# A change to a kernel

A Trainium2 kernel in Tile. Each change is traced through the code before it is run; then its result is given, and at the end why.

## The inputs

From the reference program:

~~~python
D_MODEL = 1024
BATCH = 1
SEQ = 1024
DEPTH = 1
DEC_BATCH = 1
DEC_SEQ = 32
PAST_LEN = 512
CHUNK = 64
D_MIX = D_MODEL
D_CONV = D_MIX // 2
D_RET = D_MIX - D_CONV
N_RET_HEADS = 4
HEAD_DIM = D_RET // N_RET_HEADS
CONV_WIDTH = 31
D_FF = 2816
ROPE_THETA = 10000.0
EPS = 1e-6
D_IN = 2 * D_CONV + 4 * D_RET
kernel_name = "hybrid_conformer_retention_stream_step"
_first_inputs = setup_inputs
_narrow_inputs = setup_inputs
~~~

The reference program's inputs, by name, type and shape:

~~~text
x_prompt: float32 [1, 1024, 1024]
x_sample: float32 [1, 32, 1024]
state_conv: float32 [1, 1, 30, 512]
state_ret: float32 [1, 1, 4, 128, 128]
ffn1_norm_pre: float32 [1, 1024]
ffn1_w_gate: float32 [1, 1024, 2816]
ffn1_w_up: float32 [1, 1024, 2816]
ffn1_w_down: float32 [1, 2816, 1024]
ffn1_norm_post: float32 [1, 1024]
mix_norm_pre: float32 [1, 1024]
w_in: float32 [1, 1024, 3072]
conv_w: float32 [1, 31, 512]
conv_b: float32 [1, 512]
conv_ln_g: float32 [1, 512]
conv_ln_b: float32 [1, 512]
ret_gn_g: float32 [1, 512]
w_out: float32 [1, 1024, 1024]
mix_norm_post: float32 [1, 1024]
ffn2_norm_pre: float32 [1, 1024]
ffn2_w_gate: float32 [1, 1024, 2816]
ffn2_w_up: float32 [1, 1024, 2816]
ffn2_w_down: float32 [1, 2816, 1024]
ffn2_norm_post: float32 [1, 1024]
~~~

## The kernel

This version passes the check below.

~~~python
import heapq
from contextlib import ExitStack
import numpy as np
import concourse.bass as bass
import concourse.tile as tile
from concourse import mybir
from concourse._compat import with_exitstack
F32 = mybir.dt.float32
F32R = mybir.dt.float32r
AF = mybir.ActivationFunctionType
ALU = mybir.AluOpType
P = 128
D = 1024
KD = D // P
FF = 2816
NF = FF // P
TS = 32
TP = 1024
T = TS + TP
PAST = 512
CH = [(0, 416), (416, 384), (800, 256)]
RCH = [[(0, TS), (32, P), (160, P), (288, P)], [(0, P), (128, P), (256, P)], [(0, P), (128, P)]]
GAP = 30
LCH = [(0, 446), (446, 384), (830, 256)]
LGR = [[(0, P), (128, P), (256, P), (384, 62)], RCH[1], RCH[2]]
NCV = 4
CW = 31
H = 4
EPS = 1e-6
GAMMA = [1.0 - 2.0 ** (-5 - h) for h in range(H)]
VEC = {}
_o = 0
for _n, _w in (("f1pre", 8), ("f1post", 8), ("mpre", 8), ("mpost", 8), ("f2pre", 8), ("f2post", 8),
               ("cw", NCV * CW), ("cb", NCV), ("lg", NCV), ("lb", NCV), ("gn", H), ("zc", H), ("ex", H)):
    VEC[_n] = _o
    _o += _w
NVEC = _o
TB = 4
NWL = 7
TAP = 1.5
RT = (3.0, 8.0, 1.0, 4.0)
PN = (11.0, 12.0, 9.0)
GROUPS = [[0, 1], [2, 3], [4, 5, 6], [7, 8, 9], [10, 11, 12], [13, 14, 15], [16, 17, 18], [19, 20, 21]]
@with_exitstack
def layer_kernel(ctx: ExitStack, tc: tile.TileContext, a: dict, o: dict):
    nc = tc.nc
    PS = bass.MemoryType.PSUM
    cst = ctx.enter_context(tc.tile_pool(name="cst", bufs=1))
    wsp = ctx.enter_context(tc.tile_pool(name="wsp", bufs=6))
    raw = ctx.enter_context(tc.tile_pool(name="raw", bufs=2))
    yp = ctx.enter_context(tc.tile_pool(name="yp", bufs=1))
    act = ctx.enter_context(tc.tile_pool(name="act", bufs=17))
    tmp = ctx.enter_context(tc.tile_pool(name="tmp", bufs=2))
    sml = ctx.enter_context(tc.tile_pool(name="sml", bufs=2))
    psm = ctx.enter_context(tc.tile_pool(name="psm", bufs=4, space=PS))
    pss = ctx.enter_context(tc.tile_pool(name="pss", bufs=2, space=PS))
    drm = ctx.enter_context(tc.tile_pool(name="drm", bufs=1, space=bass.MemoryType.DRAM))
    vec = cst.tile([P, NVEC], F32, name="vec")
    idn = cst.tile([P, P], F32, name="idn")
    idh = cst.tile([P, P], F32, name="idh")
    one = cst.tile([P, P], F32, name="one")
    mhalf = cst.tile([P, 4], F32, name="mhalf")
    on512 = cst.tile([P, P], F32, name="on512")
    rcol = [cst.tile([P, 4], F32, name=f"rcol{c}") for c in range(len(CH))]
    rbc = [cst.tile([P, n], F32, name=f"rbc{c}") for c, (_, n) in enumerate(CH)]
    uid = [0]
    def nm(s):
        uid[0] += 1
        return f"{s}_{uid[0]}"
    now = [0.0]
    pend = []
    def later(dt, fn):
        uid[0] += 1
        heapq.heappush(pend, (now[0] + dt, uid[0], fn))
    def advance(dt):
        now[0] += dt
        while pend and pend[0][0] <= now[0]:
            heapq.heappop(pend)[2]()
    def step():
        t, _, fn = heapq.heappop(pend)
        now[0] = max(now[0], t)
        fn()
    def flush():
        while pend:
            step()
    ready = [False] * len(CH)
    waiting = [[] for _ in CH]
    def scaled(c, fn):
        if ready[c]:
            fn()
        else:
            waiting[c].append(fn)
    def col(name, i):
        return vec[:, VEC[name] + i:VEC[name] + i + 1]
    def weight(src, eng=None, pieces=1):
        r = raw.tile([P, KD, P], F32, name=nm("raw"), tag="raw")
        hi = wsp.tile([P, KD, P], F32R, name=nm("whi"), tag="wh")
        lo = wsp.tile([P, KD, P], F32R, name=nm("wlo"), tag="wl")
        s, m = src.rearrange("p (k c) -> p k c", k=KD), KD // pieces
        def piece(i):
            e = slice(i * m, (i + 1) * m)
            nc.sync.dma_start(out=r[:, e], in_=s[:, e])
            nc.scalar.activation(hi[:, e], r[:, e], AF.Copy)
            (eng or nc.gpsimd).tensor_tensor(lo[:, e], r[:, e], hi[:, e], ALU.subtract)
        if pieces > 1:
            return (hi, lo), piece
        piece(0)
        return hi, lo
    def xtile(c, dt, s):
        return act.tile([P, CH[c][1]], dt, name=nm(s), tag=f"x{c}")
    def ttile(n, s, tag="t"):
        return tmp.tile([P, LCH[0][1]], F32, name=nm(s), tag=tag, bufs=TB if tag == "t" else 1 if tag == "dg" else 2)[:, :n]
    def gemm(ps, wx, start=True, stop=True):
        last = len(wx) - 1
        n = ps.shape[1]
        for i, ((wh, wl), (xh, xl)) in enumerate(wx):
            nc.tensor.matmul(ps, wh, xh, start=start and i == 0, stop=False)
            nc.tensor.matmul(ps, wh, xl, start=False, stop=False)
            nc.tensor.matmul(ps, wl, xh, start=False, stop=stop and i == last)
            advance(3 * (n / 2400 + 0.0025))
    def ytile(c, k, s):
        return yp.tile([P, CH[c][1]], F32, name=nm(s), tag=f"y{c}_{k}")
    def proj(c, w, xn, s):
        while len(xn[c]) < KD or None in xn[c]:
            step()
        p = mmt(CH[c][1], s)
        gemm(p, [((w[0][:, k], w[1][:, k]), xn[c][k]) for k in range(KD)])
        return p
    def mmt(n, s):
        return psm.tile([P, 512], F32, name=nm(s), tag="mm")[:, :n]
    def stt(n, s, tag="st"):
        return pss.tile([P, 512], F32, name=nm(s), tag=tag)[:, :n]
    def norm(ss, n, groups, inv, ident, done, rpre=None, rout=None, dt=(1.0, 2.5)):
        def first():
            m = len(groups)
            sp = stt(4, "sp")
            for j, (r0, w) in enumerate(groups):
                e = min(r0 + P, n)
                nc.tensor.matmul(sp[:e - r0, j:j + 1], ss[:, r0:e], one[:, 0:1], start=True, stop=True)
            full = [(P, 0, m)] if min(w for _, w in groups[-1:]) == P else [(P, 0, m - 1), (groups[-1][1], m - 1, m)]
            v = sml.tile([P, 4], F32, name=nm("v"), tag="v")
            r = rout if rout is not None else sml.tile([P, 4], F32, name=nm("r"), tag="r")
            for w, j0, j1 in full:
                vv, ss_, rr = v[:w, j0:j1], sp[:w, j0:j1], r[:w, j0:j1]
                if rpre is not None:
                    rp = rpre[:w, j0:j1]
                    t = sml.tile([P, 4], F32, name=nm("v2"), tag="v2")[:w, j0:j1]
                    nc.vector.tensor_tensor(t, ss_, rp, ALU.mult)
                    nc.vector.tensor_tensor(t, t, rp, ALU.mult)
                    ss_ = t
                nc.vector.tensor_scalar(vv, ss_, inv, EPS, ALU.mult, ALU.add)
                nc.gpsimd.tensor_tensor(rr, vv, mhalf[:w, j0:j1], ALU.pow)
                if rpre is not None:
                    nc.vector.tensor_tensor(rr, rr, rp, ALU.mult)
            dg = ttile(n, "dg", "dg")
            runs = []
            for j, (r0, w) in enumerate(groups):
                if runs and runs[-1][2] == w:
                    runs[-1][3] += 1
                else:
                    runs.append([j, r0, w, 1])
            for j, r0, w, k in runs:
                nc.vector.tensor_tensor(
                    dg[:w, r0:r0 + k * w].rearrange("p (j i) -> p j i", j=k),
                    ident[:w, None, :w].to_broadcast([w, k, w]),
                    r[:w, j:j + k, None].to_broadcast([w, k, w]),
                    ALU.mult,
                )
            def second():
                bc = stt(n, "bc", "op")
                for _, r0, w, k in runs:
                    nc.tensor.matmul(bc[:, r0:r0 + k * w], one[:w, :], dg[:w, r0:r0 + k * w], start=True, stop=True)
                done(bc)
            later(dt[1], second)
        later(dt[0], first)
    def square(s, t, n, pool=False):
        q = ttile(n, "ss", "ss") if s is None else ttile(n, "sq")
        if pool:
            nc.gpsimd.tensor_tensor(q, t, t, ALU.mult)
        else:
            nc.scalar.activation(q, t, AF.Square)
        if s is None:
            s = q
        else:
            nc.vector.tensor_tensor(s, s, q, ALU.add)
        return s
    def split_x(c, xs, g, k):
        hi = xtile(c, F32R, "xh")
        lo = xtile(c, F32R, "xl")
        nc.scalar.activation(hi, xs, AF.Copy, scale=col(g, k))
        nc.vector.scalar_tensor_tensor(lo, xs, col(g, k), hi, ALU.mult, ALU.subtract)
        return hi, lo
    def pre_norm(c, ss, dt=(1.0, 2.5)):
        n = CH[c][1]
        ready[c] = False
        def done(bc):
            nc.scalar.activation(rbc[c], bc, AF.Copy)
            ready[c] = True
            while waiting[c]:
                waiting[c].pop(0)()
        norm(ss, n, RCH[c], 1.0 / D, idn, done, rout=rcol[c], dt=dt)
    def load_x(c, src, ks=range(KD), new=None):
        o0, n = CH[c]
        xs = []
        for k in ks:
            t = new(c, k, "x") if new else xtile(c, F32, "x")
            nc.sync.dma_start(out=t, in_=src[k, :, o0:o0 + n])
            xs.append(t)
        return xs
    def post_norm(c, ss, ys, xs, g, half, dst, gpre, rpre, nxt):
        o0, n = CH[c]
        ready[c] = False
        def done(bc):
            s2 = None
            for k in range(KD):
                nc.vector.scalar_tensor_tensor(ys[k], ys[k], col(g, k), bc, ALU.mult, ALU.mult)
                (nc.vector if gpre is None and k % 2 else nc.gpsimd).tensor_tensor(xs[k], xs[k], ys[k], ALU.add)
                nc.sync.dma_start(out=dst[k, :, o0:o0 + n], in_=xs[k])
                if gpre:
                    nxt[c].append(split_x(c, xs[k], gpre, k))
                    s2 = square(s2, xs[k], n)
            if gpre:
                pre_norm(c, s2, (PN[c], 2.5))
        norm(ss, n, RCH[c], 1.0 / D, idh if half else idn, done, rpre=rpre)
    def glu_unit(c, wg, wu, xn, ffp, out, interleave=False):
        n = CH[c][1]
        if interleave:
            pg, pu = mmt(n, "pg"), mmt(n, "pu")
            for k in range(KD):
                for ps, w in ((pg, wg), (pu, wu)):
                    gemm(ps, [((w[0][:, k], w[1][:, k]), xn[c][k])], k == 0, k == KD - 1)
        else:
            pg = proj(c, wg, xn, "pg")
            pu = proj(c, wu, xn, "pu")
        def finish():
            tg = ttile(n, "tg", "sg")
            nc.vector.tensor_tensor(tg, pg, rbc[c], ALU.mult)
            sg = ttile(n, "sg")
            nc.scalar.activation(sg, tg, AF.Silu)
            h32 = ttile(n, "h32")
            nc.vector.tensor_tensor(h32, sg, pu, ALU.mult)
            hi = ffp.tile([P, n], F32R, name=nm("hh"), tag=f"hh{c}")
            lo = ffp.tile([P, n], F32R, name=nm("hl"), tag=f"hl{c}")
            nc.scalar.activation(hi, h32, AF.Copy)
            nc.vector.tensor_tensor(lo, h32, hi, ALU.subtract)
            out[c] = (hi, lo)
        scaled(c, finish)
    def ffn(xn, wgu, wdn, res, gpost, dst, gpre, ffp, ws=None, order=(0, 1, 2)):
        ys = [[None] * KD for _ in CH]
        nxt = [[] for _ in CH]
        for gi, grp in enumerate(GROUPS):
            hs = {}
            runs = [grp[:2]] + [[f] for f in grp[2:]] if gi == 0 else [[f] for f in grp]
            for run in runs:
                ws = ws or [(weight(wgu[f, 0]), weight(wgu[f, 1])) for f in run]
                for c in order:
                    for f, (wg, wu) in zip(run, ws):
                        glu_unit(c, wg, wu, xn, ffp, hs.setdefault(f, {}), c == order[0] and f == run[0] and order[0] != 0)
                ws, order = None, range(len(CH))
            wd = [weight(wdn[f]) for f in grp]
            last = gi == len(GROUPS) - 1
            if last:
                xs = [load_x(c, res) for c in range(len(CH))]
            for c, (o0, n) in enumerate(CH):
                ss = None
                for k in range(KD):
                    pd = mmt(n, "pd")
                    gemm(pd, [((w[0][:, k], w[1][:, k]), hs[f][c]) for f, w in zip(grp, wd)])
                    if gi == 0:
                        ys[c][k] = ytile(c, k, "y")
                        nc.scalar.activation(ys[c][k], pd, AF.Copy)
                    else:
                        nc.vector.tensor_tensor(ys[c][k], ys[c][k], pd, ALU.add)
                    if last:
                        ss = square(ss, ys[c][k], n)
                if last:
                    post_norm(c, ss, ys[c], xs[c], gpost, True, dst, gpre, rcol[c], nxt)
        return nxt
    def mixer(xn, mx):
        W = CW - 1 + TS + CW - 1 + TP
        msk = mx.tile([P, P], F32, name="msk")
        nc.sync.dma_start(out=msk, in_=a["msk"])
        cos, sin = [], []
        for c, (o0, n) in enumerate(CH):
            for lst, k, x in ((cos, 4, "cos"), (sin, 5, "sin")):
                t = ytile(c, k, x)
                nc.sync.dma_start(out=t, in_=a[x][:, o0:o0 + n])
                lst.append(t)
        rv = mx.tile([P, len(CH), 4, H], F32, name="rv")
        ut = []
        for i in range(NCV):
            u = mx.tile([P, W], F32, name=nm("u"), tag="uc", bufs=5)
            nc.sync.dma_start(out=u[:, 0:CW - 1], in_=a["sconv"][:, i, :])
            nc.gpsimd.memset(u[:, CW - 1 + TS:2 * (CW - 1) + TS], 0.0)
            ut.append(u)
        def glu(c, i, pb, pa):
            o0, n = CH[c]
            tb = ttile(n, "tb", "sg")
            nc.vector.tensor_tensor(tb, pb, rbc[c], ALU.mult)
            sg = ttile(n, "sgm")
            nc.scalar.activation(sg, tb, AF.Sigmoid)
            ta = ttile(n, "ta")
            nc.vector.tensor_tensor(ta, pa, rbc[c], ALU.mult)
            u = ut[i]
            if c == 0:
                nc.gpsimd.tensor_tensor(u[:, CW - 1:CW - 1 + TS], sg[:, :TS], ta[:, :TS], ALU.mult)
                nc.gpsimd.tensor_tensor(u[:, 2 * (CW - 1) + TS:2 * (CW - 1) + n], sg[:, TS:], ta[:, TS:], ALU.mult)
            else:
                nc.gpsimd.tensor_tensor(u[:, 2 * (CW - 1) + o0:2 * (CW - 1) + o0 + n], sg, ta, ALU.mult)
        for i0 in (0, 2):
            pair = [(i, weight(a["wb"][i]), weight(a["wa"][i])) for i in (i0, i0 + 1)]
            for c, (o0, n) in enumerate(CH):
                for i, wb, wa in pair:
                    pb = proj(c, wb, xn, "pb")
                    pa = proj(c, wa, xn, "pa")
                    scaled(c, lambda c=c, i=i, pb=pb, pa=pa: glu(c, i, pb, pa))
            if i0 == 0:
                for c, (o0, n) in enumerate(CH):
                    nc.gpsimd.tensor_tensor(cos[c], cos[c], rbc[c], ALU.mult)
                    nc.gpsimd.tensor_tensor(sin[c], sin[c], rbc[c], ALU.mult)
                    for j, (_, L) in enumerate(RCH[c]):
                        nc.vector.tensor_scalar(rv[:L, c, j], vec[:L, VEC["zc"]:VEC["zc"] + H], rcol[c][:L, j:j + 1], None, ALU.mult)
        cv = []
        def conv():
            for i in range(NCV):
                u = ut[i]
                nc.sync.dma_start(out=o["convs"][:, i, :], in_=u[:, TS:TS + CW - 1])
                nc.sync.dma_start(out=o["convp"][:, i, :], in_=u[:, W - (CW - 1):])
                cc = mx.tile([P, W], F32, name=nm("cv"), tag="uc", bufs=5)[:, :W - (CW - 1)]
                w = VEC["cw"] + i * CW
                m = W - (CW - 1)
                nc.vector.tensor_scalar(cc, u[:, 0:m], vec[:, w:w + 1], col("cb", i), ALU.mult, ALU.add)
                yield
                for j in range(1, CW):
                    nc.vector.scalar_tensor_tensor(cc, u[:, j:j + m], vec[:, w + j:w + j + 1], cc, ALU.mult, ALU.add)
                    yield
                cv.append(cc)
        taps = conv()
        def tap():
            if next(taps, 0) is None:
                later(TAP, tap)
        tap()
        r32 = [[None] * len(CH) for _ in range(H)]
        S = {}
        cr = [[None] * KD for _ in CH]
        def retain(h, c, j, r0, L, t):
            smp = L == TS
            o0 = CH[c][0]
            q, k, v = (t[x][:, r0:r0 + L] for x in "qkv")
            def first():
                kp = stt(P, "kp")
                nc.tensor.transpose(kp[:L], k, idn)
                sp = stt(L, "spp")
                nc.tensor.matmul(sp[:L], k, q, start=True, stop=True)
                kt = sml.tile([P, P], F32, name=nm("kt"), tag="kt")
                nc.scalar.activation(kt[:L], kp[:L], AF.Copy, scale=float(GAMMA[h] ** L))
                vp = stt(P, "vp")
                nc.tensor.transpose(vp[:L], v, idn)
                vt = sml.tile([P, P], F32, name=nm("vt"), tag="vt")
                nc.scalar.activation(vt[:L], vp[:L], AF.Copy, scale=rv[:L, c, j, h:h + 1])
                sm = sml.tile([P, P], F32, name=nm("sm"), tag="sm")
                nc.vector.tensor_tensor(sm[:L, :L], sp[:L], msk[:L, :L], ALU.mult)
                later(RT[0], lambda: second(kt, vt, sm))
            def second(kt, vt, sm):
                if smp:
                    R = sml.tile([P, P], F32, name=nm("st0"), tag="st0", bufs=1)
                    nc.sync.dma_start(out=R, in_=a["sret"][:, h, :])
                else:
                    R = S.get(h)
                up = stt(P, "up")
                nc.tensor.matmul(up, kt[:L], vt[:L], start=True, stop=True)
                op = stt(P, "op", "op")
                nc.tensor.matmul(op[:L], sm[:L, :L], vt[:L], start=True, stop=R is None)
                if R is not None:
                    nc.tensor.matmul(op[:L], q, R, start=False, stop=True)
                Sn = sml.tile([P, P], F32, name=nm("S"), tag="S", bufs=3)
                if R is None:
                    nc.scalar.activation(Sn, up, AF.Copy)
                else:
                    nc.vector.scalar_tensor_tensor(Sn, R, float(GAMMA[h] ** L), up, ALU.mult, ALU.add)
                if smp:
                    nc.sync.dma_start(out=o["rets"][:, h, :], in_=Sn)
                else:
                    S[h] = Sn
                    if o0 + r0 + L == T:
                        nc.sync.dma_start(out=o["retp"][:, h, :], in_=Sn)
                bs = sml.tile([P, 6], F32, name=nm("bs"), tag="bs")
                mv = sml.tile([P, 2], F32, name=nm("mv"), tag="mv")
                nc.vector.bn_stats(bs[:L], op[:L])
                nc.vector.bn_aggr(mv[:L], bs[:L])
                rs = sml.tile([P, 2], F32, name=nm("rs"), tag="rs")
                nc.vector.tensor_scalar(rs[:L, 0:1], mv[:L, 1:2], vec[:L, VEC["ex"] + h:VEC["ex"] + h + 1], None, ALU.add)
                nc.gpsimd.tensor_tensor(rs[:L, 1:2], rs[:L, 0:1], mhalf[:L, 0:1], ALU.pow)
                on = sml.tile([P, P], F32, name=nm("on"), tag="on")
                nc.vector.tensor_scalar(on[:L], op[:L], mv[:L, 0:1], rs[:L, 1:2], ALU.subtract, ALU.mult)
                later(RT[1], lambda: third(on))
            def third(on):
                rp = stt(L, "rp")
                nc.tensor.transpose(rp, on[:L], idn[:L, :L])
                if r32[h][c] is None:
                    r32[h][c] = ytile(c, h, "r32")
                r = r32[h][c][:, r0:r0 + L]
                nc.vector.scalar_tensor_tensor(r, rp, col("gn", h), t["g"][:, r0:r0 + L], ALU.mult, ALU.mult)
                if j == len(RCH[c]) - 1 and h == H - 1:
                    for hh in range(H):
                        n = CH[c][1]
                        hi = xtile(c, F32R, "rh")
                        lo = xtile(c, F32R, "rl")
                        nc.scalar.activation(hi, r32[hh][c], AF.Copy)
                        nc.vector.tensor_tensor(lo, r32[hh][c], hi, ALU.subtract)
                        cr[c][NCV + hh] = (hi, lo)
            later(RT[2] + RT[3] * j, first)
        def conv_norm(c):
            l0, n = LCH[c]
            cs = [cv[i][:, l0:l0 + n] for i in range(NCV)]
            s = ttile(n, "cs", "ss")
            nc.gpsimd.tensor_tensor(s, cs[0], cs[1], ALU.add)
            nc.gpsimd.tensor_tensor(s, s, cs[2], ALU.add)
            nc.gpsimd.tensor_tensor(s, s, cs[3], ALU.add)
            def mean():
                mb = stt(n, "mb", "op")
                nc.tensor.matmul(mb, on512, s, start=True, stop=True)
                s2 = None
                for i in range(NCV):
                    nc.vector.tensor_tensor(cs[i], cs[i], mb, ALU.subtract)
                    s2 = square(s2, cs[i], n)
                norm(s2, n, LGR[c], 1.0 / (NCV * P), idn, scale)
            def scale(bc):
                for i in range(NCV):
                    cn = ttile(n, "cn")
                    nc.vector.tensor_tensor(cn, cs[i], bc, ALU.mult)
                    nc.scalar.activation(cn, cn, AF.Silu, scale=col("lg", i), bias=col("lb", i))
                    hi = xtile(c, F32R, "ch")
                    lo = xtile(c, F32R, "cl")
                    for d0, s0, m in ([(0, 0, TS), (TS, TS + GAP, n - TS - GAP)] if c == 0 else [(0, 0, n)]):
                        nc.scalar.activation(hi[:, d0:d0 + m], cn[:, s0:s0 + m], AF.Copy)
                        nc.vector.tensor_tensor(lo[:, d0:d0 + m], cn[:, s0:s0 + m], hi[:, d0:d0 + m], ALU.subtract)
                    cr[c][i] = (hi, lo)
            later(2.5, mean)
        for h in range(H):
            w = {x: weight(a["w" + x][h]) for x in "qkvg"}
            for c, (o0, n) in enumerate(CH):
                ts_ = {}
                for x in "qkvg":
                    p = proj(c, w[x], xn, "p" + x)
                    t = mx.tile([P, CH[0][1]], F32, name=nm(x), tag=x, bufs=2)[:, :n] if x in "qk" else ytile(c, 6 if x == "v" else 7, x)
                    if x in "qk":
                        sw = ttile(n, "sw")
                        nc.scalar.activation(sw[0:64], p[64:128], AF.Copy)
                        nc.scalar.activation(sw[64:128], p[0:64], AF.Copy)
                        nc.vector.tensor_tensor(t, p, cos[c], ALU.mult)
                        nc.gpsimd.tensor_tensor(sw, sw, sin[c], ALU.mult)
                        nc.gpsimd.tensor_tensor(t, t, sw, ALU.add)
                    elif x == "v":
                        nc.scalar.activation(t, p, AF.Copy)
                    else:
                        nc.vector.tensor_tensor(t, p, rbc[c], ALU.mult)
                        nc.scalar.activation(t, t, AF.Silu)
                    ts_[x] = t
                for j, (r0, L) in enumerate(RCH[c]):
                    retain(h, c, j, r0, L, ts_)
                if h == H - 1:
                    for _ in taps:
                        pass
                    conv_norm(c)
        return cr
    def out_proj(cr, res, gpost, dst, gpre):
        nxt = [[] for _ in CH]
        xs = {}
        ys = [[] for _ in CH]
        for cs in ((0, 1), (2,)):
            ss = {c: None for c in cs}
            for k0 in range(0, KD, 2):
                ws = [weight(a["wo"][k]) for k in (k0, k0 + 1)]
                for c in cs:
                    n = CH[c][1]
                    for k, w in enumerate(ws, k0):
                        p = proj(c, w, cr, "po")
                        y = ytile(c, k, "y")
                        nc.scalar.activation(y, p, AF.Copy)
                        ys[c].append(y)
                        ss[c] = square(ss[c], y, n)
            for c in cs:
                xs[c] = load_x(c, res)
                post_norm(c, ss[c], ys[c], xs[c], gpost, False, dst, gpre, None, nxt)
        return nxt
    x1 = drm.tile([KD, P, T], F32, name="x1")
    x2 = drm.tile([KD, P, T], F32, name="x2")
    with tc.manual_schedule(engines={mybir.EngineType.PE}):
        nc.sync.dma_start(out=vec, in_=a["vec"])
        nc.vector.memset(one, 1.0)
        nc.vector.memset(mhalf, -0.5)
        nc.vector.memset(on512, 1.0 / (NCV * P))
        xn = [None] * len(CH)
        first = [weight(a["wgu1"][0, 0], pieces=2), weight(a["wgu1"][0, 1], nc.vector, 2)]
        c = 2
        xs, xn[c] = [], []
        for i in range(2):
            for _, piece in first:
                piece(i)
            ks = range(i * KD // 2, (i + 1) * KD // 2)
            xs += load_x(c, a["x"], ks, ytile)
            xn[c] += [split_x(c, xs[k], "f1pre", k) for k in ks]
        nc.sync.dma_start(out=idn, in_=a["idn"])
        nc.vector.tensor_scalar(idh, idn, 0.5, None, ALU.mult)
        ws = [tuple(w for w, _ in first), (weight(a["wgu1"][1, 0], nc.vector), weight(a["wgu1"][1, 1]))]
        def stat(c, xs, dt):
            ss = None
            for k in range(KD):
                ss = square(ss, xs[k], CH[c][1])
            pre_norm(c, ss, dt)
        later(3.0, lambda x=xs: stat(2, x, (3.5, 2.0)))
        for c, dt in ((0, 18.0), (1, 32.0)):
            xs = load_x(c, a["x"], new=ytile)
            xn[c] = [split_x(c, xs[k], "f1pre", k) for k in range(KD)]
            later(dt - 4.0, lambda c=c, x=xs: stat(c, x, (4.0, 2.0)))
        with tc.tile_pool(name="ff1", bufs=3) as ffp:
            xn = ffn(xn, a["wgu1"], a["wd1"], a["x"], "f1post", x1, "mpre", ffp, ws, (2, 0, 1))
        with tc.tile_pool(name="mx", bufs=1) as mx:
            xn = out_proj(mixer(xn, mx), x1, "mpost", x2, "f2pre")
        with tc.tile_pool(name="ff2", bufs=3) as ffp:
            ffn(xn, a["wgu2"], a["wd2"], x2, "f2post", o["y"], None, ffp)
            flush()
def constants():
    half = P // 2
    pos = np.concatenate([np.arange(PAST, PAST + TS), np.arange(TP)]).astype(np.float32)
    inv = (np.float64(10000.0) ** (-np.arange(half) / half)).astype(np.float32)
    ang = (pos[None, :] * inv[:, None]).astype(np.float32).astype(np.float64)
    cos, sin = np.cos(ang), np.sin(ang)
    s = P ** -0.5
    g = np.array(GAMMA)
    i = np.arange(P)
    msk = i[None, :] >= i[:, None]
    zc = s * g[None, :] ** (-(i[:, None] + 1.0))
    ex = EPS * g[None, :] ** (-2.0 * (i[:, None] + 1.0))
    f = lambda v: np.ascontiguousarray(v, dtype=np.float32)
    return dict(
        cos=f(np.concatenate([cos, cos])), sin=f(np.concatenate([-sin, sin])),
        msk=f(msk), idn=f(np.eye(P)),
    ), f(np.concatenate([zc, ex], axis=1))
def kernel(**inputs):
    import concourse.bacc as bacc
    from concourse.bass_utils import run_bass_kernel_spmd
    w = {k: np.asarray(v) for k, v in inputs.items()}
    def tiles(m):
        kk, nn = m.shape[0] // P, m.shape[1] // P
        return np.ascontiguousarray(m.reshape(kk, P, nn, P).transpose(2, 1, 0, 3)).reshape(nn, P, kk * P)
    def cols(v):
        return v.reshape(-1, P).T
    arrays, tails = constants()
    x = np.concatenate([w["x_sample"][0], w["x_prompt"][0]], axis=0)
    arrays["x"] = np.ascontiguousarray(x.T).reshape(KD, P, T)
    for i in ("1", "2"):
        arrays["wgu" + i] = np.stack([tiles(w[f"ffn{i}_w_gate"][0]), tiles(w[f"ffn{i}_w_up"][0])], axis=1)
        arrays["wd" + i] = np.ascontiguousarray(w[f"ffn{i}_w_down"][0]).reshape(NF, P, D)
    win = tiles(w["w_in"][0])
    for n, j in (("wa", 0), ("wb", 4), ("wq", 8), ("wk", 12), ("wv", 16), ("wg", 20)):
        arrays[n] = np.ascontiguousarray(win[j:j + 4])
    arrays["wo"] = tiles(w["w_out"][0])
    arrays["sconv"] = np.ascontiguousarray(w["state_conv"][0, 0].T.reshape(NCV, P, CW - 1).transpose(1, 0, 2))
    arrays["sret"] = np.ascontiguousarray(w["state_ret"][0, 0].transpose(1, 0, 2))
    arrays["vec"] = np.ascontiguousarray(np.concatenate(
        [cols(w[n][0]) for n in ("ffn1_norm_pre", "ffn1_norm_post", "mix_norm_pre", "mix_norm_post", "ffn2_norm_pre", "ffn2_norm_post")]
        + [w["conv_w"][0].T.reshape(NCV, P, CW).transpose(1, 0, 2).reshape(P, NCV * CW)]
        + [cols(w[n][0]) for n in ("conv_b", "conv_ln_g", "conv_ln_b", "ret_gn_g")] + [tails], axis=1))
    nc = bacc.Bacc("TRN2", target_bir_lowering=False, num_devices=1, dynamic_dma_scratch_size=1024)
    ins = {k: nc.dram_tensor("in_" + k, v.shape, mybir.dt.from_np(v.dtype), kind="ExternalInput").ap() for k, v in arrays.items()}
    shapes = {"y": (KD, P, T), "convp": (P, NCV, CW - 1), "convs": (P, NCV, CW - 1), "retp": (P, H, P), "rets": (P, H, P)}
    outs = {k: nc.dram_tensor("out_" + k, s, F32, kind="ExternalOutput").ap() for k, s in shapes.items()}
    with tile.TileContext(nc) as tc:
        layer_kernel(tc, ins, outs)
    r = run_bass_kernel_spmd(nc, [{"in_" + k: v for k, v in arrays.items()}], core_ids=[0]).results[0]
    y = r["out_y"].reshape(D, T).T
    conv = lambda v: v.transpose(2, 1, 0).reshape(1, 1, CW - 1, NCV * P)
    ret = lambda v: v.transpose(1, 0, 2)[None, None]
    return (np.ascontiguousarray(y[None, TS:]), np.ascontiguousarray(y[None, :TS]), conv(r["out_convp"]), ret(r["out_retp"]),
            conv(r["out_convs"]), ret(r["out_rets"]))
~~~

## The check

Each version is built for the chip and then run in the instruction-level simulator with its race detector on. The run must end, and the outputs must be finite and agree with the reference within bounds. A version can fail by a data race, a semaphore race, a deadlock, NaN or inf, wrong values, a read of memory that it has not written, or a refusal by the build. The simulator fills memory that was never written with NaN and refuses most reads of bytes that still belong to an earlier tile. Tile gives a tile its slot at its first write; tiles of one tag take their slots in the order in which the code first writes them, while other ready work may be reordered; a deadlock over slots is found when the kernel is built. The race detector takes semaphore waits and drains, with what follows from them, as order. Queue order serves between TensorE's matmuls and transposes, except in the row-tile case below; on another engine it does not order a compute instruction's write after an earlier compute instruction's read, whatever the distance. It also counts as data races, when nothing orders them, two engines on one PSUM bank and 32-partition quadrant, reads included; two matmuls from different row tiles of one tiling mode into one bank and quadrant; and two Pool instructions in which different Q7 cores both read or both write the same 16 partitions, the cores being counted from each operand's start partition. A wait on an engine's compute instruction covers its earlier compute instructions. Most reads of SBUF or PSUM bytes last written under another tensor's name are refused, padding included.

## Change 1, to the kernel above

~~~diff
--- before.py
+++ after.py
@@ -36,11 +36,13 @@
     _o += _w
 NVEC = _o
 TB = 4
+SSB = 4
 NWL = 7
 TAP = 1.5
 RT = (3.0, 8.0, 1.0, 4.0)
-PN = (11.0, 12.0, 9.0)
-GROUPS = [[0, 1], [2, 3], [4, 5, 6], [7, 8, 9], [10, 11, 12], [13, 14, 15], [16, 17, 18], [19, 20, 21]]
+PN = (3.0, 2.5)
+PT = 0.004
+GROUPS = [[0, 1], [2, 3, 4], [5, 6, 7], [8, 9, 10], [11, 12, 13], [14, 15, 16], [17, 18, 19], [20, 21]]
 @with_exitstack
 def layer_kernel(ctx: ExitStack, tc: tile.TileContext, a: dict, o: dict):
     nc = tc.nc
@@ -109,7 +111,7 @@
     def xtile(c, dt, s):
         return act.tile([P, CH[c][1]], dt, name=nm(s), tag=f"x{c}")
     def ttile(n, s, tag="t"):
-        return tmp.tile([P, LCH[0][1]], F32, name=nm(s), tag=tag, bufs=TB if tag == "t" else 1 if tag == "dg" else 2)[:, :n]
+        return tmp.tile([P, LCH[0][1]], F32, name=nm(s), tag=tag, bufs=TB if tag == "t" else 1 if tag == "dg" else SSB if tag == "ss" else 2)[:, :n]
     def gemm(ps, wx, start=True, stop=True):
         last = len(wx) - 1
         n = ps.shape[1]
@@ -210,17 +212,19 @@
     def post_norm(c, ss, ys, xs, g, half, dst, gpre, rpre, nxt):
         o0, n = CH[c]
         ready[c] = False
+        def one_tile(bc, k, s2):
+            nc.vector.scalar_tensor_tensor(ys[k], ys[k], col(g, k), bc, ALU.mult, ALU.mult)
+            (nc.vector if gpre is None and k % 2 else nc.gpsimd).tensor_tensor(xs[k], xs[k], ys[k], ALU.add)
+            nc.sync.dma_start(out=dst[k, :, o0:o0 + n], in_=xs[k])
+            if gpre:
+                nxt[c].append(split_x(c, xs[k], gpre, k))
+                s2 = square(s2, xs[k], n)
+            if k + 1 < KD:
+                later(PT * n if gpre else 0, lambda: one_tile(bc, k + 1, s2))
+            elif gpre:
+                pre_norm(c, s2, PN)
         def done(bc):
-            s2 = None
-            for k in range(KD):
-                nc.vector.scalar_tensor_tensor(ys[k], ys[k], col(g, k), bc, ALU.mult, ALU.mult)
-                (nc.vector if gpre is None and k % 2 else nc.gpsimd).tensor_tensor(xs[k], xs[k], ys[k], ALU.add)
-                nc.sync.dma_start(out=dst[k, :, o0:o0 + n], in_=xs[k])
-                if gpre:
-                    nxt[c].append(split_x(c, xs[k], gpre, k))
-                    s2 = square(s2, xs[k], n)
-            if gpre:
-                pre_norm(c, s2, (PN[c], 2.5))
+            one_tile(bc, 0, None)
         norm(ss, n, RCH[c], 1.0 / D, idh if half else idn, done, rpre=rpre)
     def glu_unit(c, wg, wu, xn, ffp, out, interleave=False):
         n = CH[c][1]
@@ -248,33 +252,39 @@
     def ffn(xn, wgu, wdn, res, gpost, dst, gpre, ffp, ws=None, order=(0, 1, 2)):
         ys = [[None] * KD for _ in CH]
         nxt = [[] for _ in CH]
+        def down(gi, grp, wd, hs, c, last):
+            n = CH[c][1]
+            ss = None
+            for k in range(KD):
+                pd = mmt(n, "pd")
+                gemm(pd, [((w[0][:, k], w[1][:, k]), hs[f][c]) for f, w in zip(grp, wd)])
+                if gi == 0:
+                    ys[c][k] = ytile(c, k, "y")
+                    nc.scalar.activation(ys[c][k], pd, AF.Copy)
+                else:
+                    nc.vector.tensor_tensor(ys[c][k], ys[c][k], pd, ALU.add)
+                if last:
+                    ss = square(ss, ys[c][k], n)
+            return ss
         for gi, grp in enumerate(GROUPS):
-            hs = {}
-            runs = [grp[:2]] + [[f] for f in grp[2:]] if gi == 0 else [[f] for f in grp]
-            for run in runs:
+            hs = {f: {} for f in grp}
+            last = gi == len(GROUPS) - 1
+            for run in [grp] if last else [grp[:2]] + [[f] for f in grp[2:]] if gi == 0 else [[f] for f in grp]:
                 ws = ws or [(weight(wgu[f, 0]), weight(wgu[f, 1])) for f in run]
+                if last:
+                    wd = [weight(wdn[f]) for f in grp]
                 for c in order:
                     for f, (wg, wu) in zip(run, ws):
-                        glu_unit(c, wg, wu, xn, ffp, hs.setdefault(f, {}), c == order[0] and f == run[0] and order[0] != 0)
+                        glu_unit(c, wg, wu, xn, ffp, hs[f], c == order[0] and f == run[0] and order[0] != 0)
+                    if last:
+                        xs = load_x(c, res)
+                        ss = down(gi, grp, wd, hs, c, last)
+                        post_norm(c, ss, ys[c], xs, gpost, True, dst, gpre, rcol[c], nxt)
                 ws, order = None, range(len(CH))
-            wd = [weight(wdn[f]) for f in grp]
-            last = gi == len(GROUPS) - 1
-            if last:
-                xs = [load_x(c, res) for c in range(len(CH))]
-            for c, (o0, n) in enumerate(CH):
-                ss = None
-                for k in range(KD):
-                    pd = mmt(n, "pd")
-                    gemm(pd, [((w[0][:, k], w[1][:, k]), hs[f][c]) for f, w in zip(grp, wd)])
-                    if gi == 0:
-                        ys[c][k] = ytile(c, k, "y")
-                        nc.scalar.activation(ys[c][k], pd, AF.Copy)
-                    else:
-                        nc.vector.tensor_tensor(ys[c][k], ys[c][k], pd, ALU.add)
-                    if last:
-                        ss = square(ss, ys[c][k], n)
-                if last:
-                    post_norm(c, ss, ys[c], xs[c], gpost, True, dst, gpre, rcol[c], nxt)
+            if not last:
+                wd = [weight(wdn[f]) for f in grp]
+                for c in order:
+                    down(gi, grp, wd, hs, c, last)
         return nxt
     def mixer(xn, mx):
         W = CW - 1 + TS + CW - 1 + TP
~~~

### Trace

1. The hunks in order.
- Constants: `SSB = 4`, `PN = (3.0, 2.5)`, `PT = 0.004`. `GROUPS` is regrouped with sizes 2,3,3,3,3,3,3,2.
- `ttile`: tag "ss" goes from 2 to 4 slots.
- `post_norm`: the loop over k becomes a chain `one_tile`, spaced by `later`. The PSUM tile `bc` (tag "op"), the s2 tile ("ss"), `ys`, `xs` and `nxt[c]` now live across several callbacks.
- `ffn`: `down` is factored out. The last group runs as one run `[20, 21]`, and each chunk does glu, `load_x`, `down`, `post_norm` before the next chunk. Tags wh/wl, x{c}, hh/hl and y{c}_k are touched.

2. Groups. The lists cover 0..21 once. Group size is at most 3 against `bufs=3` of `hh{c}`/`hl{c}`, so a group's tiles fit. A later group's tile waits at most for the earlier group's `down`, which is earlier in PE order.

3. SBUF space, in bytes per partition with 32-byte padding.
- cst 7200, wsp 6·8192 = 49152, raw 8192, yp 8·4224 = 33792, act 17·4224 = 71808.
- tmp (4+2+4+1)·1792 = 19712, sml about 6528.
- The larger scoped pool is mx: 512 + 192 + 5·4480 + 4·1664 = 29760.
- Sum 226144. The Trainium skill's SBUF page gives 224 KiB active (229376) and a descriptor scratch carved out of it. The kernel sets `dynamic_dma_scratch_size=1024`, which leaves 228352 if that figure is per partition. The margin is 2208. The sum before the change was 222560, so the usual 16 KiB scratch was evidently not taken. It fits on the printed numbers, though narrowly.

4. Weights of the last group. `ws` makes four (20 gate/up, 21 gate/up) and `wd` two, all live until chunk 2's `down`: 6 tiles against `bufs=6`. Would a seventh be needed before that? The next `weight` call is in the mixer, after the ffn returns, and its slot waits only on earlier PE work. The three `wd` of group 6 are read earlier on PE. There is no cycle.

5. x{c} slots, 17. At `load_x(c, res)`, `xn[c]` holds 16. The first xs takes the free slot; the other seven wait for chunk c's glu matmuls, already emitted. In `one_tile` at k there are 8−k xs and 2(k+1) split tiles live, which is 10+k: 10 at k=0, 13 at k=3, 17 at k=7. It fits exactly. The release of `xs[k]` needs its DMAs, add, split and square, none of which runs on PE.

6. Is `hs[f][c]` set when `down` reads it? `out[c]` is set in `finish`, which `scaled` defers if `ready[c]` is false. In the last group `ready[c]` is still True, because `post_norm(c)` clears it after `down(c)`.
For ffn2 group 0, `proj` steps until `nxt[c]` is full. `pre_norm` then fires 3.0 + 2.5 after that, roughly 6 with granularity. Chunk 0's two units take 2·16·0.527 = 16.9, chunk 2's take 10.5. All `finish` calls therefore precede the `down` calls, and at most four "mm" tiles are pending.

7. The mixer line `nc.gpsimd.tensor_tensor(cos[c], cos[c], rbc[c], ALU.mult)` runs without testing `ready`. Could it be emitted before the new `rbc[2]`? Let 0 be `post_norm(0)` in ffn1.
- bc0 comes at 3.5; seven gaps of 1.664, rounded up to gemm ticks, give k=7 near 17; ready[0] is near 23.
- Chunk 1 ends at 15.6+7.8 = 23.4; bc1 is near 27, its k=7 near 38.5, ready near 44.
- Chunk 2 ends near 39; bc2 is near 42.7, k=7 near 51, ready near 57.
- The mixer's first pair ends near 39+16.9+15.6+10.5 = 82. `rbc` and `rcol` are written before the read. Closed.

8. The "op" banks are the main suspicion: `bc` is now held about 8 to 14 units instead of one burst, with two slots. A third "op" matmul emitted between would wait on Vector work emitted later. By the times above in ffn1, bc_post0 (3.5–17), bc_pre0 (23), bc_post1 (27–38.5), bc_post2 (42.7–51) and bc_pre1 (44) overlap at most two at once, and bc_pre1's reader is emitted at once.

9. In out_proj, `post_norm(0)` and `post_norm(1)` are called together, so both banks are held from 3.5. Chunk 1's chain ends near 15, chunk 0's near 17.3. The next "op" tiles are bc_pre1 near 21 and bc_pre0 near 23. Chunk 2's projections take 8·2.62 = 21, so bc_post2 is near 24.5 and overlaps at most a brief pre tile. Could leftovers from the mixer fall in? `conv_norm(2)` and the retain callbacks were pending when out_proj began, but chunks 0 and 1 first take about 65 units of matmul. They are drained. No third holder appears.

10. In ffn2's last group `gpre` is None, so `later(0, ...)` runs the chain in the same `advance` or `step`; `flush()` finishes it inside the pool. `bc` is short there.

11. "ss" with 4 slots: in out_proj ss0 and ss1 can be open together, which makes 2. Later s2_0, s2_1, ss2 make 3. "dg" with one slot: `first` of chunk 1 waits for `second` of chunk 0, whose matmul does not depend on chunk 1. Equal 2.5 delays keep the seconds in order.

12. Remaining reads.
- `rcol[c]` as rpre is read in `norm` before `pre_norm` rewrites it, since `pre_norm` is called only at k=7.
- `x1` is read by `load_x` in out_proj after `proj` has required all eight `nxt` entries, and each append follows its DMA.
- cos reuses slot y2_4 while `one_tile(2, 4)` is emitted later. The slot's release covers all accessors, and those need bc_post2 and the loaded `xs[4]`, neither of which depends on cos.
- Operands and engines are unchanged: GpSimd touches SBUF only, and Vector takes one PSUM tensor (`bc`).
- The `one_tile` lambda binds its own k and s2.

13. Weighing: no fault is found. The riskiest new access is the delayed Vector read of `bc` in `one_tile`. It is closed by `later(PT * n if gpre else 0, ...)`, whose total stays short of the third "op" tile. The narrow SBUF margin and a slot deadlock remain as residual risks. The forecast is a pass.

Verdict before the run: it passes the check (chance of passing: 82 in 100).

### Result

The version passed the check.

## Why change 1 passed

A near version deadlocked:

~~~text
DeadlockException: Deadlock detected!
Tile ss_2377_11636 (needed by I-11637, InstActivation from kernel.py::182) is waiting for a slot of tag 'ss' of pool 'tmp' (bufs=2); all of that tag's slots are held by ss_2367_11600, ss_2372_11625.
Tile sq_2420_11794 (needed by I-11795, InstActivation from kernel.py::182) is waiting for a slot of tag 't' of pool 'tmp' (bufs=4); all of that tag's slots are held by sq_2390_11678, sq_2398_11713, sq_2409_11754, sq_2417_11789.
[cut]
~~~

From that version to this one:

~~~diff
--- before.py
+++ after.py
@@ -37,4 +37,5 @@
 NVEC = _o
 TB = 4
+SSB = 4
 NWL = 7
 TAP = 1.5
@@ -111,5 +112,5 @@
         return act.tile([P, CH[c][1]], dt, name=nm(s), tag=f"x{c}")
     def ttile(n, s, tag="t"):
-        return tmp.tile([P, LCH[0][1]], F32, name=nm(s), tag=tag, bufs=TB if tag == "t" else 1 if tag == "dg" else 2)[:, :n]
+        return tmp.tile([P, LCH[0][1]], F32, name=nm(s), tag=tag, bufs=TB if tag == "t" else 1 if tag == "dg" else SSB if tag == "ss" else 2)[:, :n]
     def gemm(ps, wx, start=True, stop=True):
         last = len(wx) - 1
~~~

The tightest place is the slot count of tag `ss` in `out_proj`. `post_norm(0)` and `post_norm(1)` are called together, and `one_tile` now spreads each sum `s2` over eight callbacks. Chunk 2 meanwhile opens its own sum in `ss[c] = square(ss[c], y, n)`. Three accumulators are open at once, and `SSB = 4` gives each a slot.

The near version lacks only that line and its use in `ttile`. Its message shows bufs=2, held by ss_2367 and ss_2372, with ss_2377 waiting. The name counter fits chunk 2's sum, then chunk 0's `s2` (po, bc, xh, xl, ss: five names), then chunk 1's (bc, xh, xl, ss after one `later`: five names). The identity of the three is likely, since the message does not name chunks.

Squares for the third sum then keep their `t` slots, because their adds need it. All four `t` slots are held, and sq_2420 waits. Neither earlier sum can finish, so no `ss` slot comes free. Which sum owns each of the four held squares is likely, not shown.

The check gives half of the deciding rule: a slot is taken at first write. Tile's release gives the other half: the slot is freed only after all accessors of its tile. The build found the cycle, so no program reached a chip.

The trace in hindsight. Step 11 decided it: "Later s2_0, s2_1, ss2 make 3" is the trio that the near version's two slots could not hold, and three is below `SSB = 4`. It did not follow the cycle through tag `t`. Step 13 put the greatest risk at `bc` instead; the near version's printed lines name `ss` and `t`, though its message is cut.

Step 4 is false in "all live until chunk 2's `down`": only the two `wd` weights are; the four gate/up weights are last read in chunk 2's `glu_unit`. The count of six against `bufs=6` stands.

Step 10 is false in "or `step`": `step` pops one callback and returns, so there the chain of `later(0, ...)` calls needs one `step` for each tile. Only `advance` runs the whole chain at once. This is harmless, since `flush()` steps until nothing is pending.

Recounted and right: 226144 bytes, 10+k slots of `x{c}`, 65 units of matmul. Step 3's scratch size was inferred. The pass settles the space and slot doubts for the build.

To carry over. When a burst that builds an accumulator tile is spread over callbacks, count how many accumulators of that tag can be open at once, and check whether temporaries waiting to be added to a blocked one can fill the slots that the open ones need.
